# A change to a kernel

A Trainium2 kernel in Tile. Each change is traced through the code before it is run; then its result is given, and at the end why.

## The inputs

From the reference program:

~~~python
D_MODEL = 1024
BATCH = 1
SEQ = 256
DEPTH = 2
ATT_HEADS = 8
ATT_HEAD_DIM = 64
ATT_WIDTH = ATT_HEADS * ATT_HEAD_DIM
POOL_GROUPS = 4
POOL_GROUP_DIM = 64
POOL_WIDTH = POOL_GROUPS * POOL_GROUP_DIM
POOL_WINDOWS = (2, 4, 8, 16)
HGRN_HEADS = 4
HGRN_KEY_DIM = 64
HGRN_VAL_DIM = 64
HGRN_WIDTH = HGRN_HEADS * HGRN_KEY_DIM
MIX_WIDTH = ATT_WIDTH + POOL_WIDTH + HGRN_HEADS * HGRN_VAL_DIM
DILATED_GROUPS = ((128, 1), (512, 4), (2048, 16))
NUM_BUCKETS = 32
MAX_DISTANCE = 1024
HGRN_CHUNK = 64
D_FF = 2816
IN_SPLITS = (ATT_WIDTH, ATT_WIDTH, ATT_WIDTH, POOL_WIDTH,
             HGRN_WIDTH, HGRN_HEADS * HGRN_VAL_DIM, HGRN_WIDTH, HGRN_WIDTH,
             HGRN_HEADS * HGRN_VAL_DIM)
IN_COLS = sum(IN_SPLITS)
EPS = 1e-6
NEG = -1e30
kernel_name = "hybrid_dilated_pool_hgrn2_encoder"
_drawn_inputs = setup_inputs
def setup_inputs(seed: int = 0) -> dict:
    key = jax.random.key(seed)
    ks = jax.random.split(key, 20)
    nrm = lambda k, shape, sc: jax.random.normal(k, shape, jnp.float32) * sc
    return {
        "x": nrm(ks[0], (BATCH, SEQ, D_MODEL), 1.0),
        "ffn1_norm": 1.0 + nrm(ks[1], (DEPTH, D_MODEL), 0.1),
        "ffn1_w_gate": nrm(ks[2], (DEPTH, D_MODEL, D_FF), D_MODEL ** -0.5),
        "ffn1_w_up": nrm(ks[3], (DEPTH, D_MODEL, D_FF), D_MODEL ** -0.5),
        "ffn1_w_down": nrm(ks[4], (DEPTH, D_FF, D_MODEL), D_FF ** -0.5),
        "mix_norm": 1.0 + nrm(ks[5], (DEPTH, D_MODEL), 0.1),
        "w_in": nrm(ks[6], (DEPTH, D_MODEL, IN_COLS), D_MODEL ** -0.5),
        "q_norm": 1.0 + nrm(ks[7], (DEPTH, ATT_HEADS, ATT_HEAD_DIM), 0.1),
        "k_norm": 1.0 + nrm(ks[8], (DEPTH, ATT_HEADS, ATT_HEAD_DIM), 0.1),
        "rel_bias": nrm(ks[9], (NUM_BUCKETS, ATT_HEADS), 0.5),
        "pool_w": nrm(ks[10], (DEPTH, POOL_GROUPS, POOL_GROUP_DIM, POOL_GROUP_DIM), POOL_GROUP_DIM ** -0.5),
        "pool_scale": 1.0 + nrm(ks[11], (DEPTH, POOL_WIDTH), 0.1),
        "hgrn_lb_logits": nrm(ks[12], (2, DEPTH, HGRN_WIDTH), 1.0),
        "hgrn_norm": 1.0 + nrm(ks[13], (DEPTH, HGRN_VAL_DIM), 0.1),
        "w_out": nrm(ks[14], (DEPTH, MIX_WIDTH, D_MODEL), MIX_WIDTH ** -0.5),
        "ffn2_norm": 1.0 + nrm(ks[15], (DEPTH, D_MODEL), 0.1),
        "ffn2_w_gate": nrm(ks[16], (DEPTH, D_MODEL, D_FF), D_MODEL ** -0.5),
        "ffn2_w_up": nrm(ks[17], (DEPTH, D_MODEL, D_FF), D_MODEL ** -0.5),
        "ffn2_w_down": nrm(ks[18], (DEPTH, D_FF, D_MODEL), D_FF ** -0.5),
    }
def setup_inputs(seed=0):
    import zlib
    import numpy as np
    out = dict(_drawn_inputs(seed))
    spreads = {}
    factors = {'q_norm': 4.349, 'k_norm': 4.621}
    for name, (base, spread) in spreads.items():
        noise = np.random.default_rng([zlib.crc32(name.encode()), seed]).standard_normal(out[name].shape)
        drawn = base * np.exp(spread * noise) if base else spread * noise
        out[name] = __import__('jax').numpy.asarray(drawn.astype(out[name].dtype))
    for name, factor in factors.items():
        out[name] = (out[name] * factor).astype(out[name].dtype)
    return out
~~~

## The kernel

This version passes the check below.

~~~python
from contextlib import ExitStack, nullcontext
import numpy as np
import concourse.bass as bass
import concourse.tile as tile
from concourse import mybir
F32 = mybir.dt.float32
F32R = mybir.dt.float32r
U8 = mybir.dt.uint8
AF = mybir.ActivationFunctionType
ALU = mybir.AluOpType
PSUM = bass.MemoryType.PSUM
DRAM = bass.MemoryType.DRAM
P = 128
D = 1024
T = 256
KC = D // P
DFF = 2816
NB = DFF // 256
DEPTH = 2
EPS = 1e-6
NEG = -1e30
LEVELS = (1, 2, 4, 8, 16)
C_GAIN = 0
C_QG = 48
C_KG = 56
C_PS = 64
C_HN = 68
C_LB = 70
C_PW = 78
N_PRM = C_PW + 512
K_ID = 0
K_BO = 128
N_CST = 256
HALF = 1024
IN_NAMES = ("hq", "q", "k", "zh", "hg", "v")
OUT_NAMES = ("pool", "a0", "rec", "a1")
WIDE = ("q", "k", "zh", "v")
IN_STEPS = [(nm, c) for nm in IN_NAMES for c in range(4 if nm in WIDE else 2)]
ORDER = (
    (
        "c:0 ga c:1 gb c:2 uv c:3 c:4 mm:0 c:5 put:0 mm:1 up:2 ns:q c:6 put:1 c:7 mm:2 up:4 c:8 put:2 nq:0 nq:1 c:9 mm:4 up:8 ns:k put:4 "
        "c:10 c:11 mm:8 up:16 put:8 c:12 nk:0 nk:1 c:13 sc:0 mm:16 up:32 put:16 c:14 sc:1 mm:32 up:64 put:32 band "
        "c:15 sc:2 tr:0 tr:1 mm:64 up:128 put:64 c:16 sc:3 tr:2 tr:3 mm:128 put:128 join c:17 tr:4 tr:5 pool c:18 rec rn1 tr:6 "
        "c:19 rn2 tr:7 o:pool pv:0 pv:1 o:a0 pv:2 pv:3 o:rec o:a1 "
    ),
    (
        "c:0 ga c:1 gb c:2 uv c:3 c:4 c:5 mm:0 ns:q put:0 c:6 mm:1 up:2 put:1 c:7 c:8 nq:0 nq:1 mm:2 up:4 put:2 c:9 ns:k mm:4 up:8 put:4 "
        "c:10 c:11 mm:8 up:16 put:8 c:12 nk:0 nk:1 c:13 mm:16 up:32 put:16 c:14 sc:0 mm:32 up:64 put:32 band "
        "c:15 sc:1 mm:64 up:128 put:64 tr:0 c:16 sc:2 tr:1 tr:2 mm:128 put:128 join c:17 sc:3 tr:3 tr:4 pool c:18 rec rn1 tr:5 "
        "c:19 rn2 tr:6 tr:7 o:pool pv:0 pv:1 o:a0 pv:2 pv:3 o:rec o:a1 "
    ),
)
LOOK = 4
FIRST = 400
T2 = 16
FFN_HALVES = 6 * NB
IN_HALVES = 24
OUT_HALVES = 8
N_HALVES = DEPTH * (2 * FFN_HALVES + IN_HALVES + OUT_HALVES)
class Trunk:
    def __init__(self, ctx, tc, x_in, wall, prm_in, rel_in, cst_in, cst2_in, msk_in, band_in, y_out):
        self.tc, self.nc = tc, tc.nc
        self.wall, self.y_out = wall, y_out
        nc = self.nc
        pool = lambda name, bufs=1, **k: ctx.enter_context(tc.tile_pool(name=name, bufs=bufs, **k))
        self.cp = pool("const")
        self.stg = pool("stage", 4)
        self.whl = pool("whl", LOOK + 1)
        self.xp = pool("xp")
        self.wk = pool("wk", 2)
        self.mx = pool("mx")
        self.pg = pool("pg", 4, space=PSUM)
        self.py = pool("py", 4, space=PSUM)
        self.dr = pool("dr", space=DRAM)
        self.stage_t, self.split_t = {}, {}
        self.n_dma = 0
        self.n_split = 0
        self.cur = 0
        self.pending = self.then = None
        self.look = LOOK
        self.x = self.cp.tile([P, 2, D], F32, name="x")
        self.prm = self.cp.tile([P, N_PRM], F32, name="prm")
        self.cst = self.cp.tile([P, N_CST], F32, name="cst")
        self.msk = self.cp.tile([P, 2 * len(LEVELS), 64], U8, name="msk")
        self.ones = self.cp.tile([P, P], F32, name="ones")
        self.bias = self.cp.tile([P, 2, 8, T], F32, name="bias")
        self.lbc = self.cp.tile([P, 3, 4], F32, name="lbc")
        self.band = self.cp.tile([P, 4, 2, T], F32, name="band")
        self.qgs = self.cp.tile([P, 8], F32, name="qgs")
        xr = x_in.rearrange("p (t d) -> p t d", t=2)
        self.ident = self.cst[:, K_ID:K_ID + P]
        nc.scalar.dma_start(self.ident, cst_in[:, K_ID:K_ID + P])
        nc.scalar.dma_start(self.prm[:, 0:C_PW], prm_in[:, 0:C_PW])
        w0 = self.stage_t[0] = self.stg.tile([P, HALF], F32, tag="stage", name="stage")
        self.n_dma = 1
        for dh in range(2):
            s = slice(dh * 512, dh * 512 + 512)
            for tt in range(2):
                nc.sync.dma_start(self.x[:, tt, s], xr[:, tt, s])
            if dh == 0:
                for j in range(2):
                    q = slice(j * HALF // 2, (j + 1) * HALF // 2)
                    nc.sync.dma_start(w0[:, q], wall[0][:, q])
        self.feed_dma(2)
        self.prm_in, self.cst_in = prm_in, cst_in
        self.bones = self.cp.tile([P, P], F32R, name="bones")
        cols = self.cp.tile([P, 4], F32, name="cols")
        self.eps, self.one = (cols[:, n:n + 1] for n in range(2))
        nc.vector.memset(self.eps, EPS)
        nc.vector.memset(self.one, 1.0)
        nc.vector.memset(self.ones, 1.0)
        self.rel_in, self.cst2_in, self.msk_in, self.band_in = rel_in, cst2_in, msk_in, band_in
    def feed_dma(self, upto):
        nc = self.nc
        while self.n_dma <= min(upto, N_HALVES - 1):
            t = self.stg.tile([P, HALF], F32, tag="stage", name="stage")
            nc.sync.dma_start(t, self.wall[self.n_dma])
            self.stage_t[self.n_dma] = t
            self.n_dma += 1
    def feed_split(self, upto):
        while self.n_split <= min(upto, N_HALVES - 1):
            self.split_part(self.n_split, 0, HALF)
            self.n_split += 1
    def split_part(self, i, c0, c1):
        nc = self.nc
        self.feed_dma(i)
        if c0 == 0:
            self.split_t[i] = (self.whl.tile([P, HALF], F32R, tag="hi", name="whi"),
                               self.whl.tile([P, HALF], F32R, tag="lo", name="wlo"))
        (hi, lo), st, s = self.split_t[i], self.stage_t[i], slice(c0, c1)
        nc.scalar.activation(hi[:, s], st[:, s], AF.Copy)
        nc.vector.tensor_tensor(lo[:, s], st[:, s], hi[:, s].bitcast(F32), op=ALU.subtract)
    def ahead(self, i):
        self.feed_dma(i + LOOK + 4)
        self.feed_split(i + self.look)
    def mm3(self, out, wh, wl, ah, al, start, stop):
        nc = self.nc
        nc.tensor.matmul(out, lhsT=wh, rhs=ah, start=start, stop=False, skip_group_check=True)
        nc.tensor.matmul(out, lhsT=wh, rhs=al, start=False, stop=False, skip_group_check=True)
        nc.tensor.matmul(out, lhsT=wl, rhs=ah, start=False, stop=stop, skip_group_check=True)
    def mm3t(self, out, ah, al, wh, wl, start, stop):
        nc = self.nc
        nc.tensor.matmul(out, lhsT=ah, rhs=wh, start=start, stop=False, skip_group_check=True)
        nc.tensor.matmul(out, lhsT=ah, rhs=wl, start=False, stop=False, skip_group_check=True)
        nc.tensor.matmul(out, lhsT=al, rhs=wh, start=False, stop=stop, skip_group_check=True)
    def half(self, i, n):
        hi, lo = self.split_t[i]
        v = lambda t: t.rearrange("p (k c) -> p k c", k=n)
        return v(hi), v(lo)
    def late_turn(self):
        if self.pending is not None:
            self.pending()
            self.pending = None
            self.look = min(self.look + 1, LOOK)
    def gate_up(self, i0, gu, mid=None):
        for q in range(4):
            if q == 1:
                self.late_turn()
            if q == 2 and mid is not None:
                mid()
            if q == 3 and self.then is not None:
                self.then()
                self.then, self.look = None, LOOK
            self.ahead(i0 + q)
            wh, wl = self.half(i0 + q, 2)
            for tt in range(2):
                s = slice(tt * P, tt * P + P)
                for kk in range(2):
                    k = 2 * q + kk
                    self.mm3t(gu[tt], self.xh[:, k, s], self.xl[:, k, s], wh[:, kk, :], wl[:, kk, :],
                              start=(k == 0), stop=(k == KC - 1))
    def proj_pair(self, i0, accs, mid=None):
        self.ahead(i0)
        ws = [self.half(i0 + n, KC) for n in range(4)]
        order = [(kc, n) for kc in range(4) for n in range(4)] + [(kc, n) for n in range(4) for kc in range(4, KC)]
        for kc, n in order:
            if (kc, n) == (2, 0):
                self.late_turn()
            if (kc, n) == (KC - 1, 1) and mid is not None:
                mid()
            wh, wl = ws[n]
            self.mm3(accs[n // 2][:, n % 2, :], wh[:, kc, :], wl[:, kc, :], self.xh[:, kc, :], self.xl[:, kc, :],
                     start=(kc == 0 and n % 2 == 0), stop=(kc == KC - 1 and n % 2 == 1))
    def proj_half(self, i, acc, c):
        self.ahead(i)
        wh, wl = self.half(i, KC)
        for kc in range(KC):
            self.mm3(acc[:, c, :], wh[:, kc, :], wl[:, kc, :], self.xh[:, kc, :], self.xl[:, kc, :],
                     start=(kc == 0 and c == 0), stop=(kc == KC - 1 and c == 1))
    def wide_half(self, i, accs, c):
        self.ahead(i)
        wh, wl = self.half(i, 2)
        for tt in range(2):
            s = slice(tt * P, tt * P + P)
            for kk in range(2):
                k = 2 * c + kk
                self.mm3t(accs[tt], self.xh[:, k, s], self.xl[:, k, s], wh[:, kk, :], wl[:, kk, :],
                          start=(k == 0), stop=(k == KC - 1))
    def down(self, i, ys, ah, al, first, last, mid=None, post=None):
        for dh in range(2):
            self.ahead(i + dh)
            wh, wl = self.half(i + dh, 2)
            for tt in range(2):
                s = slice(tt * P, tt * P + P)
                for f in range(2):
                    self.mm3t(ys[2 * dh + tt], ah[:, f, s], al[:, f, s], wh[:, f, :], wl[:, f, :],
                              start=(first and f == 0), stop=(last and f == 1))
                if post is not None:
                    post(dh, tt)
            if dh == 0 and mid is not None:
                mid()
    def t2(self, name, dt=F32):
        return self.wk.tile([P, 2, T], dt, tag="t2", name=name, bufs=T2)
    def split(self, src):
        hi, lo = self.t2("hi", F32R), self.t2("lo", F32R)
        self.nc.scalar.activation(hi, src, AF.Copy)
        self.nc.vector.tensor_tensor(lo, src, hi.bitcast(F32), op=ALU.subtract)
        return hi, lo
    def new_xt(self):
        self.xh = self.xp.tile([P, KC, T], F32R, tag="xh", name="xh")
        self.xl = self.xp.tile([P, KC, T], F32R, tag="xl", name="xl")
        self.ss = self.wk.tile([P, 64], F32, tag="ss", name="ss", bufs=2)[:, 0:4]
        self.xps = {}
    def parts(self, stage, k, src):
        nc = self.nc
        g = self.prm[:, C_GAIN + stage * 8 + k:C_GAIN + stage * 8 + k + 1]
        nc.scalar.activation(self.xh[:, k, :], src, AF.Copy, scale=g)
        nc.vector.scalar_tensor_tensor(self.xl[:, k, :], src, g, self.xh[:, k, :].bitcast(F32),
                                       op0=ALU.mult, op1=ALU.subtract)
    def squares(self, stage, dh, tt):
        nc = self.nc
        sq = self.t2("sq").rearrange("p a t -> p (a t)")
        n = 2 * dh + tt
        nc.scalar.activation(sq, self.x[:, tt, dh * 512:dh * 512 + 512], AF.Square, accum_out=self.ss[:, n:n + 1])
        if n == 3 and stage % 3 != 2:
            self.tables = self.tc.keep_in_program_order(
                nc.scalar.preload_act_table_set("natural_log_exp_and_others"))
    def turn(self, stage, dh, tt):
        nc = self.nc
        for j in range(4):
            k = 4 * dh + j
            if tt == 0 and j % 2 == 0:
                self.xps[k // 2] = self.pg.tile([P, 2, T], F32, tag="g", name="xps")
            nc.tensor.transpose(self.xps[k // 2][:, j % 2, tt * P:tt * P + P], self.x[:, tt, k * P:k * P + P], self.ident)
        if tt == 1:
            for k in range(4 * dh, 4 * dh + 4):
                self.parts(stage, k, self.xps[k // 2][:, k % 2, :])
    def rms(self, rows=False):
        nc = self.nc
        rc = self.rc = self.wk.tile([P, 2], F32, tag="rc", name="rc", bufs=2)
        nc.vector.tensor_tensor(rc, self.ss[:, 0:2], self.ss[:, 2:4], op=ALU.add)
        with self.tc.issue_after(self.tables.ins):
            nc.scalar.activation(rc, rc, AF.Ln, scale=1.0 / D, bias=self.eps)
        nc.scalar.activation(rc, rc, AF.Exp, scale=-0.5)
        if rows:
            dg = self.wk.tile([P, 2, P], F32, tag="dg", name="dg", bufs=1)
            for tt in range(2):
                nc.vector.tensor_scalar(dg[:, tt, :], self.ident, rc[:, tt:tt + 1], None, op0=ALU.mult)
            ps = self.pg.tile([P, 512], F32, tag="g", name="rps")
            nc.tensor.matmul(ps[:, 0:T], lhsT=self.ones, rhs=dg.rearrange("p a t -> p (a t)"), start=True, stop=True)
            self.r = self.wk.tile([P, T], F32, tag="r", name="r", bufs=1)
            nc.scalar.activation(self.r, ps[:, 0:T], AF.Copy)
    def rb(self):
        return self.r[:, None, :].to_broadcast([P, 2, T])
    def ffn(self, stage, post):
        nc = self.nc
        i0 = self.cur
        seq = []
        for b in range(NB):
            seq += [("g", b), ("g+", b)]
            if b:
                seq.append(("d", b - 1))
        seq.append(("d", NB - 1))
        idx = {s: i0 + 2 * n for n, s in enumerate(seq)}
        hs = {}
        ys = None
        for b in range(NB):
            if b == 3 and stage == 0:
                self.setup_loads(silu)
            if b == 6 and stage == 0:
                self.setup()
            gu = [self.pg.tile([P, 512], F32, tag="g", name="gu") for _ in range(2)]
            self.gate_up(idx["g", b], gu, mid=turn if b == 1 else None)
            if b == 0:
                self.rms()
            g2 = self.t2("g2")
            h = self.t2("h")
            for tt in range(2):
                r = self.rc[:, tt:tt + 1]
                silu = nc.scalar.activation(g2[:, tt, :], gu[tt][:, 0:256], AF.Silu, scale=r)
                nc.vector.scalar_tensor_tensor(h[:, tt, :], gu[tt][:, 256:512], r, g2[:, tt, :], op0=ALU.mult, op1=ALU.mult)
            def turn(h=h, b=b):
                hp = self.pg.tile([P, 2, T], F32, tag="g", name="hp")
                for f in range(2):
                    for tt in range(2):
                        nc.tensor.transpose(hp[:, f, tt * P:tt * P + P], h[:, tt, f * P:f * P + P], self.ident)
                hs[b] = self.split(hp)
            if b == 0:
                ys = [self.py.tile([P, 512], F32, tag="y", name="ya") for _ in range(4)]
            else:
                self.down(idx["d", b - 1], ys, *hs[b - 1], first=(b == 1), last=False, mid=turn)
        nxt = self.xt_hook(stage)
        nxt()
        self.down(idx["d", NB - 1], ys, *hs[NB - 1], first=False, last=True,
                  post=lambda dh, tt: self.add(ys[2 * dh + tt], 0.5, dh, tt, post))
        self.cur = i0 + FFN_HALVES
    def xt_hook(self, stage):
        return self.new_xt if stage < 5 else (lambda: None)
    def add(self, y, by, dh, tt, post):
        s = self.x[:, tt, dh * 512:dh * 512 + 512]
        self.nc.vector.scalar_tensor_tensor(s, y, by, s, op0=ALU.mult, op1=ALU.add)
        post(dh, tt)
    def to_stage(self, stage):
        def post(dh, tt):
            self.squares(stage, dh, tt)
            self.late_turn()
            self.pending = lambda: self.turn(stage, dh, tt)
        return post
    def out_part(self, dh, tt):
        yr = self.y_out.rearrange("p (t d) -> p t d", t=2)
        s = slice(dh * 512, dh * 512 + 512)
        self.nc.sync.dma_start(yr[:, tt, s], self.x[:, tt, s])
    def setup_loads(self, after):
        nc = self.nc
        cst2 = self.mx.tile([32, 1024], F32, tag="dw", name="cst2", bufs=2)
        rel = self.mx.tile([32, 8], F32, tag="rel", name="rel")
        mskf = self.mx.tile([P, 2 * len(LEVELS), 64], F32, tag="Kp", name="mskf")
        with self.tc.issue_after(after.ins):
            nc.scalar.dma_start(cst2, self.cst2_in)
            nc.scalar.dma_start(rel, self.rel_in)
            nc.scalar.dma_start(self.cst[:, K_BO:], self.cst_in[:, K_BO:])
            nc.scalar.dma_start(self.prm[:, C_PW:], self.prm_in[:, C_PW:])
            nc.scalar.dma_start(mskf, self.msk_in.rearrange("p (l c) -> p l c", c=64))
            nc.scalar.dma_start(self.band, self.band_in.rearrange("p (g s t) -> p g s t", g=4, s=2))
        self.later = cst2, rel, mskf
    def setup(self):
        nc = self.nc
        cst2, rel, mskf = self.later
        nc.vector.tensor_copy(self.msk, mskf)
        nc.vector.tensor_copy(self.bones, self.cst[:, K_BO:K_BO + P])
        ps = self.pg.tile([P, 512], F32, tag="g", name="bps")
        nc.tensor.matmul(ps[0:8, :], lhsT=rel, rhs=cst2[:, 0:512], start=True, stop=True)
        brow = self.mx.tile([8, 512], F32, tag="dw", name="brow", bufs=2)
        nc.vector.scalar_tensor_tensor(brow, ps[0:8, :], -1.0, cst2[0:8, 512:1024], op0=ALU.mult, op1=ALU.subtract)
        dr = self.dr.tile([8, 512], F32, name="drow")
        nc.gpsimd.dma_start(dr, brow)
        skew = self.dr.tile([P, 8, 512], F32, name="skew")
        a, b = dr[:, :], skew[:, :, :]
        nc.gpsimd.dma_start(skew, bass.AP(tensor=a.tensor, offset=a.offset, ap=[[0, P], [512, 8], [1, 512]]))
        for qt in range(2):
            src = bass.AP(tensor=b.tensor, offset=b.offset + 255 - 128 * qt, ap=[[8 * 512 - 1, P], [512, 8], [1, 256]])
            nc.gpsimd.dma_start(self.bias[:, qt], src)
        nc.vector.scalar_tensor_tensor(self.qgs, self.prm[:, C_QG:C_QG + 8], -0.125, self.prm[:, C_KG:C_KG + 8],
                                       op0=ALU.mult, op1=ALU.mult)
    def lower_bounds(self):
        nc = self.nc
        l0 = self.prm[:, C_LB:C_LB + 4]
        l1 = self.prm[:, C_LB + 4:C_LB + 8]
        tl = lambda n: self.mx.tile([P, 4], F32, tag="lb" + n, name="lb" + n)
        m, e0, e1, s, lb, z = (tl(n) for n in ("m", "e0", "e1", "s", "lb", "z"))
        nc.vector.tensor_tensor(m, l0, l1, op=ALU.max)
        nc.vector.tensor_tensor(e0, l0, m, op=ALU.subtract)
        nc.vector.tensor_tensor(e1, l1, m, op=ALU.subtract)
        with self.tc.issue_after(self.tables.ins):
            nc.scalar.activation(e0, e0, AF.Exp)
            nc.scalar.activation(e1, e1, AF.Exp)
        nc.vector.tensor_tensor(s, e0, e1, op=ALU.add)
        nc.vector.reciprocal(s, s)
        nc.vector.tensor_tensor(e0, e0, s, op=ALU.mult)
        nc.vector.tensor_tensor(e1, e1, s, op=ALU.mult)
        nc.vector.tensor_tensor(lb, e0, e1, op=ALU.add)
        nc.vector.tensor_tensor(lb, lb, e0, op=ALU.subtract)
        nc.vector.tensor_scalar(e1, lb, -1.0, 1.0, op0=ALU.mult, op1=ALU.add)
        nc.vector.tensor_copy(self.lbc[:, 0, :], lb)
        nc.vector.tensor_copy(self.lbc[:, 2, :], e1)
        nc.vector.tensor_scalar(z, e1, 0.0, NEG, op0=ALU.is_le, op1=ALU.mult)
        nc.vector.tensor_scalar(e1, e1, 2.0 ** -40, None, op0=ALU.max)
        nc.scalar.activation(e1, e1, AF.Ln)
        nc.vector.tensor_tensor(self.lbc[:, 1, :], e1, z, op=ALU.add)
    def mixer(self, l):
        nc = self.nc
        mx, pg, py = self.mx, self.pg, self.py
        i0 = self.cur
        o0 = i0 + IN_HALVES
        V = {}
        def tl(tag, shape, dt=F32, **k):
            return mx.tile(shape, dt, tag=tag, name=tag, **k)
        def bank(name):
            return pg.tile([P, 2, T], F32, tag="g", name=name)
        def gates_evac(ga, gb):
            fl = V["fl"] = tl("dw", [P, 4, T], bufs=2)
            nc.vector.tensor_tensor(fl[:, 0:2, :], ga, self.rb(), op=ALU.mult)
            nc.vector.tensor_tensor(fl[:, 2:4, :], gb, self.rb(), op=ALU.mult)
        def gates_a():
            fl = V["fl"]
            ta = V["ta"] = tl("dw", [P, 4, T], bufs=2)
            nc.scalar.activation(ta, fl, AF.Abs)
            nc.scalar.activation(ta, ta, AF.Exp, scale=-1.0)
            nc.scalar.activation(ta, ta, AF.Ln, bias=self.one)
            nc.vector.scalar_tensor_tensor(ta, fl, 0.0, ta, op0=ALU.min, op1=ALU.subtract)
        def gates_b():
            fl, ls = V["fl"], V["ta"]
            k = V["k"] = tl("k", [P, 4, T])
            nc.vector.tensor_tensor(k, ls, fl, op=ALU.subtract)
            f = tl("dw", [P, 4, T], bufs=2)
            nc.scalar.activation(f, ls, AF.Exp)
            if l == 0:
                nc.scalar.activation(k, k, AF.Exp)
            else:
                for h in range(4):
                    nc.scalar.activation(k[:, h, :], k[:, h, :], AF.Exp, bias=self.lbc[:, 1, h:h + 1])
                    nc.vector.tensor_scalar(f[:, h, :], f[:, h, :], self.lbc[:, 2, h:h + 1], self.lbc[:, 0, h:h + 1],
                                            op0=ALU.mult, op1=ALU.add)
            V["tot", 1] = f.rearrange("p h t -> p (h t)")
        def hq_evac(acc):
            q = V["q"] = tl("q", [P, 4, T])
            r = self.r[0:64, None, 0:T].to_broadcast([64, 2, T])
            r2 = self.r[64:128, None, 0:T].to_broadcast([64, 2, T])
            nc.vector.tensor_tensor(q[0:64, 0:4:2, :], acc[0:64], r, op=ALU.mult)
            nc.vector.tensor_tensor(q[64:128, 1:4:2, :], acc[64:128], r2, op=ALU.mult)
            nc.scalar.activation(q[64:128, 0:4:2, :], q[0:64, 0:4:2, :], AF.Copy)
            nc.scalar.activation(q[0:64, 1:4:2, :], q[64:128, 1:4:2, :], AF.Copy)
        def lev_init():
            q, k, f = V["q"], V["k"], V["tot", 1].rearrange("p (h t) -> p h t", h=4)
            U = V["U"] = tl("U", [P, 4, T])
            W = V["W"] = tl("W", [P, 4, T])
            a, b = slice(0, 64), slice(64, 128)
            nc.scalar.activation(W[a], k[a], AF.Copy)
            nc.scalar.activation(U[b], k[b], AF.Copy)
            nc.vector.tensor_tensor(U[a], q[a], f[a], op=ALU.mult)
            nc.vector.tensor_tensor(W[b], q[b], f[b], op=ALU.mult)
            V["tots"] = tl("dw", [P, 4 * T], bufs=2)
        def lev_up(m):
            n = 2 * T // m
            o = 4 * T - 4 * n
            old = V["tot", m // 2].rearrange("p (n c) -> p n c", c=2)
            for nm, c in (("U", 1), ("W", 0)):
                t = V[nm].rearrange("p h t -> p (h t)").rearrange("p (n c) -> p n c", c=m)[:, :, c * m // 2:(c + 1) * m // 2]
                nc.vector.tensor_tensor(t, t, old[:, :, 1 - c:2 - c].to_broadcast([P, 4 * T // m, m // 2]), op=ALU.mult)
            if m < 128:
                new = V["tot", m] = V["tots"][:, o:o + 2 * n]
                nc.vector.tensor_tensor(new[:, :, None], old[:, :, 0:1], old[:, :, 1:2], op=ALU.mult)
        def lev_mm(m):
            if m == 0:
                ps = V["ps", m] = [py.tile([P, 512], F32, tag="y", name="lev")]
            else:
                ps = V["ps", m] = [py.tile([P, 512], F32, tag="y", name="lev") for _ in range(2)]
                U, W = V["U"], V["W"]
                dirs = ((slice(0, 64), W, U), (slice(64, 128), U, W))
            for hb in range(8):
                h, b = divmod(hb, 2)
                if m < 64:
                    for d in range(1 if m == 0 else 2):
                        for e in range(2):
                            s = slice(b * P + e * 64, b * P + e * 64 + 64)
                            a, c = (V["k"][:, h, s], V["q"][:, h, s]) if m == 0 else \
                                (dirs[d][1][dirs[d][0], h, s], dirs[d][2][dirs[d][0], h, s])
                            nc.tensor.matmul(ps[d][e * 64:e * 64 + 64, hb * 64:hb * 64 + 64], lhsT=a, rhs=c,
                                             start=(hb == 0), stop=(hb == 7), skip_group_check=True)
                    continue
                for d in range(2):
                    p, K, Q = dirs[d]
                    if m == 64:
                        s, t = (slice(b * P + e * 64, b * P + e * 64 + 64) for e in (d, 1 - d))
                        nc.tensor.matmul(ps[d][p, hb * 64:hb * 64 + 64], lhsT=K[p, h, s], rhs=Q[p, h, t],
                                         start=(hb == 0), stop=(hb == 7), skip_group_check=True)
                    elif b == 0:
                        s, t = (slice(e * P, e * P + P) for e in (d, 1 - d))
                        nc.tensor.matmul(ps[d][:, h * P:h * P + P], lhsT=K[p, h, s], rhs=Q[p, h, t],
                                         start=(h == 0), stop=(h == 3), skip_group_check=True)
        def lev_put(m):
            ps = V["ps", m]
            f = lambda t: t.rearrange("p a b -> p (a b)")
            v = lambda t: t.rearrange("p (a b) -> p a b", b=64)
            if m == 0:
                V["A"] = tl("A", [P, 8, 64])
                nc.scalar.activation(f(V["A"]), ps[0], AF.Copy)
            elif m < 32:
                for d in range(2):
                    n = 2 * LEVELS.index(m) + d
                    nc.vector.copy_predicated(V["A"], self.msk[:, n, None, :].to_broadcast([P, 8, 64]), v(ps[d]))
            elif m == 32:
                for d in range(2):
                    for e in range(2):
                        p, c = slice(e * 64 + d * 32, e * 64 + d * 32 + 32), slice((1 - d) * 32, (1 - d) * 32 + 32)
                        nc.scalar.activation(V["A"][p, :, c], v(ps[d])[p, :, c], AF.Copy)
            elif m == 64:
                V["Ad"] = tl("Ad", [P, 8, P])
                for d in range(2):
                    p, c = slice(d * 64, d * 64 + 64), slice((1 - d) * 64, (1 - d) * 64 + 64)
                    nc.scalar.activation(V["Ad"][p, :, c], v(ps[d])[p], AF.Copy)
            else:
                V["Ao"] = tl("Kp", [P, 8, P])
                for d in range(2):
                    nc.scalar.activation(f(V["Ao"][:, 4 * d:4 * d + 4]), ps[d], AF.Copy)
        def lev_join():
            for e in range(2):
                p = slice(e * 64, e * 64 + 64)
                nc.vector.tensor_copy(V["Ad"][p, :, p], V["A"][p])
        def rec_mm():
            ops = V["ops"] = bank("ops")
            vh = V["vh"]
            for hp in range(2):
                for e in range(2):
                    h = 2 * hp + e
                    for tb in range(2):
                        for n, sb in enumerate((tb, 1 - tb)):
                            A = V["Ad"][:, 2 * h + tb, :] if sb == tb else V["Ao"][:, 4 * sb + h, :]
                            nc.tensor.matmul(ops[e * 64:e * 64 + 64, hp, tb * P:tb * P + P],
                                             lhsT=vh[:, sb, h * 64:h * 64 + 64], rhs=A,
                                             start=(hp == 0 and tb == 0 and n == 0),
                                             stop=(hp == 1 and tb == 1 and n == 1), skip_group_check=True)
        def head_rs(sq, tag):
            ps = pg.tile([P, 512], F32, tag="g", name="hss")
            f = lambda t: t.rearrange("p a t -> p (a t)")
            hi, lo = sq
            nc.tensor.matmul(ps, lhsT=self.bones, rhs=f(hi), start=True, stop=False)
            nc.tensor.matmul(ps, lhsT=self.bones, rhs=f(lo), start=False, stop=True)
            rs = self.t2(tag)
            rf = rs.rearrange("p a t -> p (a t)")
            nc.scalar.activation(rf, ps, AF.Ln, scale=1.0 / 64, bias=self.eps)
            nc.scalar.activation(rf, rf, AF.Exp, scale=-0.5)
            return rs
        def rec_squares():
            sq = self.t2("sq")
            nc.scalar.activation(sq, V["ops"], AF.Square)
            V["osq"] = self.split(sq)
        def rec_norm():
            ops = V["ops"]
            rs = head_rs(V["osq"], "rrs")
            nc.vector.tensor_tensor(rs, rs, ops, op=ALU.mult)
            nc.vector.scalar_tensor_tensor(rs, rs, self.prm[:, C_HN + l:C_HN + l + 1], V["hg"],
                                           op0=ALU.mult, op1=ALU.mult)
            V["yrec"] = self.split(rs)
        def hg_evac(acc):
            hg = V["hg"] = tl("hg", [P, 2, T])
            t = self.t2("hgt")
            nc.vector.tensor_tensor(hg, acc, self.rb(), op=ALU.mult)
            nc.scalar.activation(t, hg, AF.Abs)
            nc.scalar.activation(t, t, AF.Exp, scale=-1.0)
            nc.scalar.activation(t, t, AF.Ln, bias=self.one)
            nc.vector.scalar_tensor_tensor(t, hg, 0.0, t, op0=ALU.min, op1=ALU.subtract)
            nc.scalar.activation(t, t, AF.Exp)
            nc.vector.tensor_tensor(hg, hg, t, op=ALU.mult)
        def qk_evac(which, accs):
            ss = V["ss" + which] = tl("hs", [P, 2, 8], bufs=2)
            for tt in range(2):
                z = V["z" + which, tt] = self.t2("z" + which).rearrange("p a t -> p (a t)")
                nc.scalar.activation(z, accs[tt], AF.Copy, scale=self.rc[:, tt:tt + 1])
                sq = self.t2("sq").rearrange("p a t -> p (a t)")
                nc.scalar.activation(sq, z, AF.Square)
                nc.vector.tensor_reduce(ss[:, tt, :], sq.rearrange("p (h c) -> p h c", c=64), axis=mybir.AxisListType.X, op=ALU.add)
            nc.scalar.activation(ss, ss, AF.Ln, scale=1.0 / 64, bias=self.eps)
            nc.scalar.activation(ss, ss, AF.Exp, scale=-0.5)
        def qk_scale(which):
            for tt in range(2):
                z = V["z" + which, tt].rearrange("p (h c) -> p h c", c=64)
                nc.vector.tensor_tensor(z, z, V["ss" + which][:, tt, :, None].to_broadcast([P, 8, 64]), op=ALU.mult)
        def qk_turn(which, j):
            H, L = (V[nm + which] if j else V.setdefault(nm + which, tl(nm + which, [P, 4, T], F32R)) for nm in "HL")
            tp = bank("tp")
            for n in range(2):
                for tt in range(2):
                    c = (2 * j + n) * P
                    nc.tensor.transpose(tp[:, n, tt * P:tt * P + P], V["z" + which, tt][:, c:c + P], self.ident)
            s = slice(2 * j, 2 * j + 2)
            if which == "k":
                nc.scalar.activation(H[:, s, :], tp, AF.Copy)
                nc.vector.tensor_tensor(L[:, s, :], tp, H[:, s, :].bitcast(F32), op=ALU.subtract)
                return
            for n in range(2):
                i = 2 * j + n
                g = self.qgs[:, 4 * l + i:4 * l + i + 1]
                nc.scalar.activation(H[:, i, :], tp[:, n, :], AF.Copy, scale=g)
                nc.vector.scalar_tensor_tensor(L[:, i, :], tp[:, n, :], g, H[:, i, :].bitcast(F32),
                                               op0=ALU.mult, op1=ALU.subtract)
        def tok_evac(dst, accs):
            for tt in range(2):
                nc.scalar.activation(dst[:, tt, :], accs[tt], AF.Copy, scale=self.rc[:, tt:tt + 1])
        def att_scores(hp):
            sc = [bank("sc") for _ in range(2)]
            for qt in range(2):
                s = slice(qt * P, qt * P + P)
                for n, (a, b) in enumerate(("HH", "HL", "LH")):
                    for e in range(2):
                        p = slice(e * 64, e * 64 + 64)
                        nc.tensor.matmul(sc[e][:, qt, :], lhsT=V[a + "q"][p, hp, s], rhs=V[b + "k"][p, hp, :],
                                         start=(qt == 0 and n == 0), stop=(qt == 1 and n == 2), skip_group_check=True)
            for e in range(2):
                softmax(2 * hp + e, sc[e])
        def softmax(h, sc):
            pt = V["P", h] = self.t2("P")
            st = tl("st", [P, 8], bufs=3)
            for qt in range(2):
                nc.vector.tensor_tensor_reduce(pt[:, qt, :], sc[:, qt, :], self.bias[:, qt, h, :], scale=1.0,
                                               scalar=3.0e38, op0=ALU.add, op1=ALU.min, accum_out=st[:, qt:qt + 1])
            for qt in range(2):
                nc.scalar.activation(pt[:, qt, :], pt[:, qt, :], AF.Exp, scale=-1.0, bias=st[:, qt:qt + 1],
                                     accum_out=st[:, 4 + qt:5 + qt])
            nc.vector.reciprocal(st[:, 6:8], st[:, 4:6])
            for qt in range(2):
                nc.vector.tensor_scalar(pt[:, qt, :], pt[:, qt, :], st[:, 6 + qt:7 + qt], None, op0=ALU.mult)
        def att_tr(h):
            pt = V["P", h]
            tp = py.tile([P, 2, T], F32, tag="y", name="tp")
            for kt in range(2):
                for qt in range(2):
                    nc.tensor.transpose(tp[:, kt, qt * P:qt * P + P], pt[:, qt, kt * P:kt * P + P], self.ident)
            pT = V["PT", h] = self.t2("PT")
            nc.scalar.activation(pT, tp, AF.Copy)
        def att_pv(hp):
            va = V["va"]
            if hp % 2 == 0:
                V["pv"] = bank("pv")
            pv = V["pv"]
            for kt in range(2):
                for e in range(2):
                    h = 2 * hp + e
                    nc.tensor.matmul(pv[e * 64:e * 64 + 64, hp % 2, :], lhsT=va[:, kt, h * 64:h * 64 + 64],
                                     rhs=V["PT", h][:, kt, :], start=(kt == 0 and hp % 2 == 0),
                                     stop=(kt == 1 and hp % 2 == 1), skip_group_check=True)
            if hp % 2 == 1:
                V["yatt", hp // 2] = self.split(pv)
        def pool_band():
            ps = bank("pbs")
            for j in range(2):
                for st in range(2):
                    for e in range(2):
                        g = 2 * j + e
                        nc.tensor.matmul(ps[e * 64:e * 64 + 64, j, :], lhsT=V["uh"][:, st, g * 64:g * 64 + 64],
                                         rhs=self.band[:, g, st, :], start=(j == 0 and st == 0), stop=(j == 1 and st == 1),
                                         skip_group_check=True)
            pm = V["pm"] = tl("pm", [P, 2, T])
            nc.scalar.activation(pm, ps, AF.Copy)
        def pool_out():
            ps = bank("pps")
            for n in range(2):
                c = C_PW + (2 * l + n) * P
                nc.tensor.matmul(ps[:, n, :], lhsT=self.prm[:, c:c + P], rhs=V["pm"][:, n, :], start=(n == 0),
                                 stop=(n == 1), skip_group_check=True)
            yh, yl = V["ypool"] = self.t2("yh", F32R), self.t2("yl", F32R)
            for n in range(2):
                sc = self.prm[:, C_PS + 2 * l + n:C_PS + 2 * l + n + 1]
                nc.scalar.activation(yh[:, n, :], ps[:, n, :], AF.Copy, scale=sc)
                nc.vector.scalar_tensor_tensor(yl[:, n, :], ps[:, n, :], sc, yh[:, n, :].bitcast(F32),
                                               op0=ALU.mult, op1=ALU.subtract)
        ga, gb = bank("ga"), bank("gb")
        self.proj_pair(i0, (ga, gb), mid=lambda: self.rms(rows=True))
        gates_evac(ga, gb)
        if l == 0:
            self.lower_bounds()
        V["va"] = tl("va", [P, 2, 512])
        V["uh"] = tl("uh", [P, 2, 512])
        V["vh"] = V["uh"][:, :, T:]
        ev = {
            "hq": hq_evac, "hg": hg_evac,
            "q": lambda a: qk_evac("q", a), "k": lambda a: qk_evac("k", a), "v": lambda a: tok_evac(V["va"], a),
            "zh": lambda a: tok_evac(V["uh"], a),
        }
        acc = {}
        def take(n):
            nm, c = IN_STEPS[n]
            wide = nm in WIDE
            if c == 0:
                acc[nm] = [pg.tile([P, 512], F32, tag="g", name=nm) for _ in range(2)] if wide else bank(nm)
            (self.wide_half if wide else self.proj_half)(i0 + 4 + n, acc[nm], c)
            if c == (3 if wide else 1):
                ev[nm](acc[nm])
        ys = []
        def out(nm):
            n = OUT_NAMES.index(nm)
            if n == 0:
                ys.extend(py.tile([P, 512], F32, tag="y", name="wo") for _ in range(4))
            src = V["yatt", int(nm[1])] if nm[0] == "a" else V["y" + nm]
            last = n == len(OUT_NAMES) - 1
            if last:
                self.new_xt()
            post = lambda dh, tt: self.add(ys[2 * dh + tt], 1.0, dh, tt, self.to_stage(3 * l + 2))
            self.down(o0 + 2 * n, ys, *src, first=n == 0, last=last, post=post if last else None)
        do = {
            "c": take, "ga": gates_a, "gb": gates_b, "uv": lev_init, "up": lev_up, "mm": lev_mm,
            "put": lev_put, "join": lev_join, "band": pool_band, "pool": pool_out, "ns": qk_scale, "nq": lambda j: qk_turn("q", j),
            "nk": lambda j: qk_turn("k", j), "sc": att_scores, "tr": att_tr, "pv": att_pv, "rec": rec_mm,
            "rn1": rec_squares, "rn2": rec_norm, "o": out,
        }
        for step in ORDER[l].split():
            nm, _, arg = step.partition(":")
            with self.tc.high_priority(offset=FIRST) if nm in ("ga", "gb", "uv", "up") else nullcontext():
                do[nm](*([int(arg) if arg.isdigit() else arg] if arg else []))
        self.cur = o0 + OUT_HALVES
    def body(self):
        nc = self.nc
        self.new_xt()
        idle = self.pg.tile([P, 512], F32, tag="g", name="idle")
        for _ in range(12):
            self.nc.tensor.matmul(idle[:, 0:P], lhsT=self.ones, rhs=self.ones, start=True, stop=True)
        for j in range(2):
            self.split_part(0, j * HALF // 2, (j + 1) * HALF // 2)
        self.n_split = 1
        for tt in range(2):
            self.turn(0, 0, tt)
        self.feed_dma(5)
        def second():
            for tt in range(2):
                self.turn(0, 1, tt)
        def sums():
            for dh in range(2):
                for tt in range(2):
                    self.squares(0, dh, tt)
        self.pending, self.then, self.look = second, sums, 0
        for l in range(DEPTH):
            self.ffn(3 * l, self.to_stage(3 * l + 1))
            self.mixer(l)
            self.ffn(3 * l + 2, self.to_stage(3 * l + 3) if l + 1 < DEPTH else self.out_part)
def trunk_kernel(tc, *aps):
    with ExitStack() as ctx:
        ctx.enter_context(tc.manual_schedule(engines={mybir.EngineType.SP, mybir.EngineType.PE}))
        Trunk(ctx, tc, *aps).body()
def _cols(w):
    n = w.shape[1] // P
    return w.reshape(KC, P, n, P).transpose(2, 1, 0, 3).reshape(n, P, HALF)
def _wides(w):
    return w.reshape(4, 2, P, 512).transpose(0, 2, 1, 3).reshape(4, P, HALF)
def _pairs(g, u):
    v = lambda w: w.reshape(4, 2, P, NB, 256).transpose(3, 0, 2, 1, 4)
    return np.concatenate([v(g), v(u)], axis=-1).reshape(4 * NB, P, HALF)
def _rows(w):
    n = w.shape[0] // 256
    return w.reshape(n, 2, P, 2, 512).transpose(0, 3, 2, 1, 4).reshape(2 * n, P, HALF)
def _in_order():
    a = np.arange
    part = lambda o: a(o, o + 256)
    ff, fb = part(2304), part(2560)
    gates = np.concatenate([np.concatenate([ff[64 * h:64 * h + 64], fb[64 * h:64 * h + 64]]) for h in range(4)])
    cols = dict(q=a(0, 512), k=a(512, 1024), v=a(1024, 1536), zh=np.concatenate([part(1536), part(2048)]), hq=part(1792), hg=part(2816))
    return [("gates", gates)] + [(n, cols[n]) for n in IN_NAMES]
def _out_order():
    a = np.arange
    rows = dict(a0=a(0, 256), a1=a(256, 512), pool=a(512, 768), rec=a(768, 1024))
    return np.concatenate([rows[n] for n in OUT_NAMES])
def _pack(inp):
    wall = np.empty((N_HALVES, P, HALF), np.float32)
    n = 0
    def put(a):
        nonlocal n
        wall[n:n + len(a)] = a
        n += len(a)
    for l in range(DEPTH):
        for part in ("ffn1", "mix", "ffn2"):
            if part == "mix":
                for nm, cols in _in_order():
                    put((_wides if nm in WIDE else _cols)(inp["w_in"][l][:, cols]))
                put(_rows(inp["w_out"][l][_out_order()]))
                continue
            gu = _pairs(inp[part + "_w_gate"][l], inp[part + "_w_up"][l])
            d = _rows(inp[part + "_w_down"][l])
            for b in range(NB):
                put(gu[4 * b:4 * b + 4])
                if b:
                    put(d[2 * b - 2:2 * b])
            put(d[2 * NB - 2:])
    prm = np.zeros((P, N_PRM), np.float32)
    for l in range(DEPTH):
        for s, nm in enumerate(("ffn1_norm", "mix_norm", "ffn2_norm")):
            c = C_GAIN + (3 * l + s) * 8
            prm[:, c:c + 8] = inp[nm][l].reshape(8, P).T
        prm[:, C_QG + 4 * l:C_QG + 4 * l + 4] = inp["q_norm"][l].reshape(4, P).T
        prm[:, C_KG + 4 * l:C_KG + 4 * l + 4] = inp["k_norm"][l].reshape(4, P).T
        prm[:, C_PS + 2 * l:C_PS + 2 * l + 2] = inp["pool_scale"][l].reshape(2, P).T
        prm[0:64, C_HN + l] = inp["hgrn_norm"][l]
        prm[64:128, C_HN + l] = inp["hgrn_norm"][l]
        for h in range(4):
            prm[0:64, C_LB + 4 * l + h] = inp["hgrn_lb_logits"][0, l, 64 * h:64 * h + 64]
            prm[64:128, C_LB + 4 * l + h] = inp["hgrn_lb_logits"][1, l, 64 * h:64 * h + 64]
        for n_ in range(2):
            c = C_PW + (2 * l + n_) * P
            prm[0:64, c:c + 64] = inp["pool_w"][l, 2 * n_]
            prm[64:128, c + 64:c + 128] = inp["pool_w"][l, 2 * n_ + 1]
    x = np.ascontiguousarray(inp["x"][0].reshape(2, P, D).transpose(1, 0, 2).reshape(P, 2 * D))
    return x, wall, prm
def _constants():
    cst = np.zeros((P, N_CST), np.float32)
    cst[:, K_ID:K_ID + P] = np.eye(P)
    cst[0:64, K_BO:K_BO + 64] = 1.0
    cst[64:128, K_BO + 64:K_BO + 128] = 1.0
    t, s = np.arange(T)[None, :], np.arange(T)[:, None]
    band = np.zeros((P, 4, 2, T), np.float32)
    for g, win in enumerate((2, 4, 8, 16)):
        lo, hi = np.clip(t - win // 2, 0, T), np.clip(t + win - win // 2, 0, T)
        w = ((s >= lo) & (s < hi)) / (hi - lo) - (s == t)
        band[:, g] = w.astype(np.float32).reshape(2, P, T).transpose(1, 0, 2)
    rel = np.arange(511) - 255
    n = np.abs(rel)
    large = 8 + (np.log(np.maximum(n, 1) / 8.0) / np.log(128.0) * 8).astype(np.int64)
    buck = np.where(rel > 0, 16, 0) + np.where(n < 8, n, np.minimum(large, 15))
    cnt = (n <= 64).astype(int) + (rel % 4 == 0) + (rel % 16 == 0)
    cst2 = np.zeros((32, 1024), np.float32)
    cst2[buck, np.arange(511)] = 1.0
    cst2[:8, 512:1023] = np.where(cnt > 0, np.log(np.maximum(cnt, 1)), NEG)
    s, t = np.arange(P)[:, None] % 64, np.arange(64)[None, :]
    same = lambda m: s // (2 * m) == t // (2 * m)
    msk = np.stack([same(m) & (s // m != t // m) & ((s < t) if d == 0 else (s > t)) for m in LEVELS for d in range(2)], 1)
    return cst, cst2, msk.astype(np.float32).reshape(P, 2 * len(LEVELS) * 64), band.reshape(P, 8 * T)
def kernel(**inputs):
    import concourse.bacc as bacc
    from concourse.bass_utils import run_bass_kernel_spmd
    inp = {k: np.asarray(v) for k, v in inputs.items()}
    x, wall, prm = _pack(inp)
    cst, cst2, msk, band = _constants()
    arrays = dict(x=x, w_all=wall, params=prm, rel=np.ascontiguousarray(inp["rel_bias"]), cst=cst, cst2=cst2, msk=msk, band=band)
    nc = bacc.Bacc("TRN2", target_bir_lowering=False, num_devices=1)
    args = [nc.dram_tensor(n, a.shape, mybir.dt.from_np(a.dtype), kind="ExternalInput").ap() for n, a in arrays.items()]
    args.append(nc.dram_tensor("y_t", (P, 2 * D), F32, kind="ExternalOutput").ap())
    with tile.TileContext(nc) as tc:
        trunk_kernel(tc, *args)
    r = run_bass_kernel_spmd(nc, [arrays], core_ids=[0])
    y = r.results[0]["y_t"].reshape(P, 2, D).transpose(1, 0, 2).reshape(1, T, D)
    return np.ascontiguousarray(y)
~~~

## The check

Each version is built for the chip and then run in the instruction-level simulator with its race detector on. The run must end, and the outputs must be finite and agree with the reference within bounds. A version can fail by a data race, a semaphore race, a deadlock, NaN or inf, wrong values, a read of memory that it has not written, or a refusal by the build. The simulator fills memory that was never written with NaN and refuses most reads of bytes that still belong to an earlier tile. Tile gives a tile its slot at its first write; tiles of one tag take their slots in the order in which the code first writes them, while other ready work may be reordered; a deadlock over slots is found when the kernel is built.

## Change 1, to the kernel above

~~~diff
--- before.py
+++ after.py
@@ -33,21 +33,21 @@
 N_CST = 256
 HALF = 1024
 IN_NAMES = ("hq", "q", "k", "zh", "hg", "v")
-OUT_NAMES = ("pool", "a0", "rec", "a1")
+OUT_NAMES = ("pool", "rec", "a0", "a1")
 WIDE = ("q", "k", "zh", "v")
 IN_STEPS = [(nm, c) for nm in IN_NAMES for c in range(4 if nm in WIDE else 2)]
 ORDER = (
     (
         "c:0 ga c:1 gb c:2 uv c:3 c:4 mm:0 c:5 put:0 mm:1 up:2 ns:q c:6 put:1 c:7 mm:2 up:4 c:8 put:2 nq:0 nq:1 c:9 mm:4 up:8 ns:k put:4 "
-        "c:10 c:11 mm:8 up:16 put:8 c:12 nk:0 nk:1 c:13 sc:0 mm:16 up:32 put:16 c:14 sc:1 mm:32 up:64 put:32 band "
-        "c:15 sc:2 tr:0 tr:1 mm:64 up:128 put:64 c:16 sc:3 tr:2 tr:3 mm:128 put:128 join c:17 tr:4 tr:5 pool c:18 rec rn1 tr:6 "
-        "c:19 rn2 tr:7 o:pool pv:0 pv:1 o:a0 pv:2 pv:3 o:rec o:a1 "
+        "c:10 c:11 mm:8 up:16 put:8 c:12 nk:0 nk:1 c:13 sc:0 mm:16 up:32 put:16 c:14 mm:32 up:64 put:32 band "
+        "c:15 sc:1 tr:0 tr:1 mm:64 up:128 put:64 c:16 mm:128 put:128 join pool c:17 rec rn1 sc:2 tr:2 tr:3 c:18 rn2 tr:4 tr:5 "
+        "c:19 sc:3 o:pool/0 pv:0 o:pool/1 tr:6 pv:1 o:rec/0 tr:7 o:rec/1 pv:2 o:a0/0 pv:3 o:a0/1 o:a1/0 o:a1/1 "
     ),
     (
         "c:0 ga c:1 gb c:2 uv c:3 c:4 c:5 mm:0 ns:q put:0 c:6 mm:1 up:2 put:1 c:7 c:8 nq:0 nq:1 mm:2 up:4 put:2 c:9 ns:k mm:4 up:8 put:4 "
-        "c:10 c:11 mm:8 up:16 put:8 c:12 nk:0 nk:1 c:13 mm:16 up:32 put:16 c:14 sc:0 mm:32 up:64 put:32 band "
-        "c:15 sc:1 mm:64 up:128 put:64 tr:0 c:16 sc:2 tr:1 tr:2 mm:128 put:128 join c:17 sc:3 tr:3 tr:4 pool c:18 rec rn1 tr:5 "
-        "c:19 rn2 tr:6 tr:7 o:pool pv:0 pv:1 o:a0 pv:2 pv:3 o:rec o:a1 "
+        "c:10 c:11 mm:8 up:16 put:8 c:12 nk:0 nk:1 c:13 mm:16 up:32 put:16 c:14 mm:32 up:64 put:32 sc:0 band "
+        "c:15 mm:64 up:128 put:64 sc:1 c:16 mm:128 put:128 join tr:0 tr:1 pool c:17 rec rn1 sc:2 tr:2 c:18 rn2 tr:3 tr:4 "
+        "c:19 sc:3 tr:5 o:pool/0 pv:0 o:pool/1 tr:6 pv:1 o:rec/0 tr:7 o:rec/1 pv:2 o:a0/0 pv:3 o:a0/1 o:a1/0 o:a1/1 "
     ),
 )
 LOOK = 4
@@ -196,8 +196,8 @@
                 k = 2 * c + kk
                 self.mm3t(accs[tt], self.xh[:, k, s], self.xl[:, k, s], wh[:, kk, :], wl[:, kk, :],
                           start=(k == 0), stop=(k == KC - 1))
-    def down(self, i, ys, ah, al, first, last, mid=None, post=None):
-        for dh in range(2):
+    def down(self, i, ys, ah, al, first, last, mid=None, post=None, dhs=(0, 1)):
+        for dh in dhs:
             self.ahead(i + dh)
             wh, wl = self.half(i + dh, 2)
             for tt in range(2):
@@ -602,7 +602,7 @@
                 nc.vector.tensor_scalar(pt[:, qt, :], pt[:, qt, :], st[:, 6 + qt:7 + qt], None, op0=ALU.mult)
         def att_tr(h):
             pt = V["P", h]
-            tp = py.tile([P, 2, T], F32, tag="y", name="tp")
+            tp = bank("tp") if ys else py.tile([P, 2, T], F32, tag="y", name="tp")
             for kt in range(2):
                 for qt in range(2):
                     nc.tensor.transpose(tp[:, kt, qt * P:qt * P + P], pt[:, qt, kt * P:kt * P + P], self.ident)
@@ -667,16 +667,17 @@
             if c == (3 if wide else 1):
                 ev[nm](acc[nm])
         ys = []
-        def out(nm):
-            n = OUT_NAMES.index(nm)
-            if n == 0:
+        def out(part):
+            nm, dh = part.split("/")
+            n, dh = OUT_NAMES.index(nm), int(dh)
+            if n == 0 and dh == 0:
                 ys.extend(py.tile([P, 512], F32, tag="y", name="wo") for _ in range(4))
             src = V["yatt", int(nm[1])] if nm[0] == "a" else V["y" + nm]
             last = n == len(OUT_NAMES) - 1
-            if last:
+            if last and dh == 0:
                 self.new_xt()
             post = lambda dh, tt: self.add(ys[2 * dh + tt], 1.0, dh, tt, self.to_stage(3 * l + 2))
-            self.down(o0 + 2 * n, ys, *src, first=n == 0, last=last, post=post if last else None)
+            self.down(o0 + 2 * n, ys, *src, first=n == 0, last=last, post=post if last else None, dhs=(dh,))
         do = {
             "c": take, "ga": gates_a, "gb": gates_b, "uv": lev_init, "up": lev_up, "mm": lev_mm,
             "put": lev_put, "join": lev_join, "band": pool_band, "pool": pool_out, "ns": qk_scale, "nq": lambda j: qk_turn("q", j),
~~~

### Trace

1. The hunks, in order.
 - `OUT_NAMES` becomes `("pool", "rec", "a0", "a1")`. It touches the order of the `wo` accumulation and the packing of `w_out`.
 - `ORDER[0]` and `ORDER[1]`: `sc`, `tr`, `pool`, `rec`, `rn1`, `rn2` and `pv` move, and `o:` steps gain `/0` or `/1`. This touches PSUM tags "g" (4 slots) and "y" (4 slots), and SBUF tags "t2" (16) and "st" (3).
 - `down` gains `dhs=(0, 1)`.
 - `att_tr` takes `bank("tp")` (tag "g") once `ys` is filled, otherwise a "y" tile.
 - `out` takes `nm/dh` and runs one half of `down`.

2. `OUT_NAMES` and weights. `_out_order` builds rows with `np.concatenate([rows[n] for n in OUT_NAMES])`, so the host order follows the new tuple: pool at halves 0 and 1, rec at 2 and 3, a0 at 4 and 5, a1 at 6 and 7. `out` uses `o0 + 2 * n` plus `dh` from `dhs=(dh,)`. The new step order visits o0+0 to o0+7 in sequence, so `ahead(i + dh)` sees rising indices. This agrees.

3. Parsing and names. `"o:pool/0".partition(":")` gives arg `pool/0`, which is not a digit and goes through as a string; `split("/")` yields `pool` and `0`. `ys` is assigned before any step runs, so the closure in `att_tr` resolves. `self.new_xt()` runs once, at `o:a1/0`. The lambda's own `dh` parameter shadows the outer one harmlessly. For each `ys[2*dh+tt]`, `first` is n == 0 and `last` is n == 3, so every bank starts in pool and stops in a1. This closes.

4. Who produces each source before `o:`? `V["ypool"]` comes from `pool`, before `c:17`. `V["yrec"]` comes from `rn2` after `c:18`. `V["yatt", 0]` is set at `pv:1`, before `o:rec/0`; `V["yatt", 1]` is set at `pv:3`, before `o:a0/1` and `o:a1/0`. `rec` needs `Ad` and `Ao`: `put:128` and `join` precede it in both layers. `tr` h=2,3 follows `sc:1`, h=4,5 follows `sc:2`, and h=6,7 follows `sc:3`. In layer 1, `tr:5` is after `c:19`, and `sc:2` is before it. `pv:0` reads PT 0 and 1, `pv:3` reads PT 6 and 7 after `tr:7`. All are in order.

5. Tag "t2", layer 0, live tiles in code order. After `nk:1` the z tiles are dead. `sc:0` leaves P0, P1 (2); `sc:1` adds P2, P3 (4); `tr:0 tr:1` exchange P for PT (4). `pool` adds yh, yl (6). `rn1` adds sq, hi, lo (9 peak, 8 after). `sc:2` adds P4, P5 (10). `tr:2 tr:3` stay at 10. `rn2` takes rrs, then hi and lo (at most 13), ending at 10. `sc:3` reaches 12 after `tr:4 tr:5`. All stay under 16. "st" has 3 slots and each is spent within its own softmax. This closes.

6. Tag "y". The level tiles are two per `mm`, released by `put`; `tr:0 tr:1` use one each before `mm:64`. At `o:pool/0` and `o:pool/1` four `wo` tiles take all four slots, two at each, with every earlier "y" reader already issued. `tr:6` and `tr:7` come after that and use "g" through `bank("tp") if ys`. This closes.

7. Tag "g", `self.pg = pool("pg", 4, space=PSUM)`. Each tile is [P, 512] or [P, 2, T] F32, 2 KiB, one bank: four tiles at most. The early part is unchanged up to `c:13`: k's two accumulators plus a `tp` is 3, zh's two plus `tp` is 3. Then `sc:0` uses 2 with zh evacuated; `c:14` opens hg (1), `band` makes 2; `c:15` evacuates hg; `sc:1` takes 2.

8. Tag "g" from `c:16`, layer 0. IN_STEPS 16 to 19 are `v`, c = 0 to 3. At `c:16`, `acc[nm] = [pg.tile(...) for _ in range(2)]`, and `wide_half` writes both in its `tt` loop. Their only readers are in `tok_evac`, called at c == 3, after the `c:19` matmuls. So v holds 2 slots from `c:16` through `c:19`. `pool` takes `pps`, freed by its evacuation: 3, back to 2. After `c:17`, `rec` writes `ops = V["ops"] = bank("ops")`: 3 held. `rn1` reads ops with Square, but that is not its last reader: `rec_norm` has `nc.vector.tensor_tensor(rs, rs, ops, op=ALU.mult)`.

9. Next step is `sc:2`: `sc = [bank("sc") for _ in range(2)]`. Its first matmul, qt=0, n=0, e=0, writes sc[0]: slot 4. The second, e=1, first-writes sc[1]: slot 5, and only four exist. Can any of the four be freed before that matmul?
 - sc[0] is read by `softmax`, which waits for its accumulation; the remaining matmuls into sc[0] (n=1, 2 and qt=1) lie after the blocked matmul on TensorE.
 - v's two tiles need the `c:18` and `c:19` matmuls, both later on TensorE.
 - ops needs `rs` from `head_rs`, whose matmuls `nc.tensor.matmul(ps, lhsT=self.bones, rhs=f(hi), ...)` belong to `rn2`, after `c:18`.

10. Could TensorE run these later matmuls first? `tc.manual_schedule(engines={mybir.EngineType.SP, mybir.EngineType.PE})` covers TensorE, so its instructions stay as written. The Trainium skill's page on TensorE likewise has matmuls start and complete in program order, with only weight loads pulled ahead. Freeing `ops` by way of `hss` would not help either: `hss` is itself a "g" tile, first written after both sc tiles. The wait is closed on itself.

11. Is this count contradicted by the passing order? There, `c:16 sc:3` holds v (2) plus sc (2) = 4; `pool` then 3; `c:18 rec rn1` gives 3, with no `sc` until `rn2`; `c:19` evacuates v, and `rn2` adds `hss` to ops. The highest is exactly 4, so the same counting admits the earlier version and rejects the new one.

12. Layer 1 has the same stretch, `c:16 ... pool c:17 rec rn1 sc:2 tr:2 c:18 rn2`: v 2, ops 1, sc 2 = 5 again. The tail after `c:19` is fine: `sc:3` takes 2, `pv` with `tp` takes 2, and v and ops are gone.

13. Weighing: the host order, half indices, producers, "t2", "st" and "y" all close. The one fault is the fifth "g" tile at `sc:2`, first met in layer 0. It depends on no timing, since every release lies behind the blocked matmul on TensorE. The forecast is a slot deadlock, found when the kernel is built, before any value is computed.

Verdict before the run: it deadlocks (chance of passing: 3 in 100).

### Result

The version deadlocked.

~~~text
DeadlockException: Deadlock detected!
Tile whi_2805 (needed by I-2807, InstActivation from kernel.py::131) is waiting for a slot of tag 'hi' of pool 'whl' (bufs=5); all of that tag's slots are held by whi_2440, whi_2522, whi_2632, whi_2674, whi_2761.
Tile sc_2714 (needed by I-2716, InstMatmult from kernel.py::587) is waiting for a slot of tag 'g' of pool 'pg' (bufs=4); all of that tag's slots are held by ops_2690, sc_2713, v_2628, v_2629.
Tile stage_2803 (needed by I-2804, InstDMACopy from kernel.py::117) is waiting for a slot of tag 'stage' (without tag= or offset=, a tile's tag is its name) of pool 'stage' (bufs=4); all of that tag's slots are held by stage_2520, stage_2630, stage_2672, stage_2759.
If the tiles on a line above must be live at the same time, raise bufs= for their tag or give some of them another tag.
  line 815, in kernel: with tile.TileContext(nc) as tc:
~~~

## Trying a fix

Step 9 found it: `sc_2714` waits for tag 'g' of pool 'pg' while `v_2628`, `v_2629`, `ops_2690` and `sc_2713` hold its four slots. The `whi` and `stage` lines only queue behind. A repair must keep `ops` out of `sc:2`, in both layers.

~~~diff
--- before.py
+++ after.py
@@ -41,5 +41,5 @@
         "c:0 ga c:1 gb c:2 uv c:3 c:4 mm:0 c:5 put:0 mm:1 up:2 ns:q c:6 put:1 c:7 mm:2 up:4 c:8 put:2 nq:0 nq:1 c:9 mm:4 up:8 ns:k put:4 "
         "c:10 c:11 mm:8 up:16 put:8 c:12 nk:0 nk:1 c:13 sc:0 mm:16 up:32 put:16 c:14 mm:32 up:64 put:32 band "
-        "c:15 sc:1 tr:0 tr:1 mm:64 up:128 put:64 c:16 mm:128 put:128 join pool c:17 rec rn1 sc:2 tr:2 tr:3 c:18 rn2 tr:4 tr:5 "
+        "c:15 sc:1 tr:0 tr:1 mm:64 up:128 put:64 c:16 mm:128 put:128 join pool c:17 sc:2 rec rn1 tr:2 tr:3 c:18 rn2 tr:4 tr:5 "
         "c:19 sc:3 o:pool/0 pv:0 o:pool/1 tr:6 pv:1 o:rec/0 tr:7 o:rec/1 pv:2 o:a0/0 pv:3 o:a0/1 o:a1/0 o:a1/1 "
     ),
@@ -47,5 +47,5 @@
         "c:0 ga c:1 gb c:2 uv c:3 c:4 c:5 mm:0 ns:q put:0 c:6 mm:1 up:2 put:1 c:7 c:8 nq:0 nq:1 mm:2 up:4 put:2 c:9 ns:k mm:4 up:8 put:4 "
         "c:10 c:11 mm:8 up:16 put:8 c:12 nk:0 nk:1 c:13 mm:16 up:32 put:16 c:14 mm:32 up:64 put:32 sc:0 band "
-        "c:15 mm:64 up:128 put:64 sc:1 c:16 mm:128 put:128 join tr:0 tr:1 pool c:17 rec rn1 sc:2 tr:2 c:18 rn2 tr:3 tr:4 "
+        "c:15 mm:64 up:128 put:64 sc:1 c:16 mm:128 put:128 join tr:0 tr:1 pool c:17 sc:2 rec rn1 tr:2 c:18 rn2 tr:3 tr:4 "
         "c:19 sc:3 tr:5 o:pool/0 pv:0 o:pool/1 tr:6 pv:1 o:rec/0 tr:7 o:rec/1 pv:2 o:a0/0 pv:3 o:a0/1 o:a1/0 o:a1/1 "
     ),
~~~

With `sc:2` before `rec`, tag 'g' holds two `v` and two `sc` tiles; `softmax` frees the latter without later TensorE work. Then `ops` makes three and `hss` four. Tag "t2" rises to 8 at `sc:2`, 11 within `rn1` and at most 13 in `rn2`, under 16. In the tail, `pv` with `tp` needs two 'g' slots. The remaining risk is a fault beyond the first deadlock, which stopped the build before any value was computed. Chance of passing: 91 in 100.

The patched version passed the check.

The run confirms that with `sc:2` ahead of `rec` both layers build and the values agree; the patched version was not run on a chip. The patch cures the fault. It gives up the scores between `rn1` and `rn2`, where transposes and `c:18` remain. "A repair must keep `ops` out of `sc:2`" is too strong: `ops` could stay live there in a tag with a free slot, such as "y".

## Why change 1 failed

The rule comes from the message and the code: when all of a tag's slots are held, one must be released before another of its tiles is first written. Here each release needed TensorE work placed after the blocked write, in an order that `manual_schedule` keeps. The earlier passing kernel has the same `bank("ops")`, but there all score steps precede `rec`.

On a chip. The build stops while the instructions are being ordered, so no program exists and nothing reaches a chip.

The trace in hindsight. Steps 8 to 10 decided it. Step 10's reliance on `manual_schedule` keeps builder behaviour partly unseen; the runs agree with it.

Step 6 is false in "The level tiles are two per `mm`": `mm:0` allocates one. Its "`tr:0 tr:1` use one each before `mm:64`" holds only in layer 0; in layer 1 both follow `mm:128`. Step 7's order of `sc:0` before `c:14` likewise holds only in layer 0; in layer 1 `sc:0` follows `c:14`, so hg and two sc tiles make 3, still under four. None of these affects the finding.

Step 5 counts "t2" for layer 0 only; the same count for layer 1 reaches at most 13, under 16. The first result settles the count in layer 0; step 12's repeat of five in layer 1 was never reached, since the patched version moves `sc:2` in both layers.

To carry over. When steps of a hand-ordered TensorE schedule are moved, recount each tag whose tiles they touch at every first write, holding each tile until its last reader, and check whether that reader is, or needs, TensorE work placed after the blocked write.
